# A change to a kernel

A Trainium2 kernel in raw Bass. Each change is traced through the code before it is run; then its result is given, and at the end why.

## The inputs

From the reference program:

~~~python
D_MODEL = 1024
BATCH = 1
SEQ = 512
DEPTH = 1
HEAD_DIM = 64
ROPE_THETA = 10000.0
RMS_EPS = 1e-6
NEG_INF = -1e30
Q_BLOCK = 64
A_HEADS = 8
IDX_HEADS = 8
IDX_DIM = 32
DSA_TOPK_MAX = 256
B_HEADS = 8
B_KV_HEADS = 2
B_GROUP = B_HEADS // B_KV_HEADS
CMP_LEN = 32
CMP_STRIDE = 16
CMP_HIDDEN = 128
SLC_LEN = 64
SLC_TOPN = 16
WINDOW = 512
N_GROUPS = 4
EXPERTS_PER_GROUP = 8
N_EXPERTS = N_GROUPS * EXPERTS_PER_GROUP
TOP_K_INNER = 2
D_EXPERT = 256
MOE_BLOCK = 256
IN_SPLITS = (A_HEADS * HEAD_DIM, HEAD_DIM, HEAD_DIM, IDX_HEADS * IDX_DIM, IDX_DIM, IDX_HEADS,
             B_HEADS * HEAD_DIM, 6 * B_KV_HEADS * HEAD_DIM, 3 * B_HEADS, D_MODEL, D_MODEL)
IN_WIDTH = sum(IN_SPLITS)
SPLIT_POINTS = tuple(int(v) for v in np.cumsum(IN_SPLITS)[:-1])
DEPTH_2 = 2
MIX_WIDTH = D_MODEL
ATT_WIDTH = MIX_WIDTH // 2
FOURIER_WIDTH = MIX_WIDTH - ATT_WIDTH
N_HEADS = 8
HEAD_DIM_2 = ATT_WIDTH // (2 * N_HEADS)
V_HEAD_DIM = 2 * HEAD_DIM_2
N_FGROUPS = 4
Q_BLOCK_2 = 128
def setup_inputs(seed=0):
    out = dict(first_inputs(seed))
    for name, value in second_inputs(seed + 1).items():
        if name != "x":
            out[name + "_2"] = value
    return out
def setup_inputs(seed=0):
    import zlib
    import numpy as np
    out = dict(_drawn_inputs(seed))
    spreads = {}
    factors = {'pe_k': 8.0,
     'b_group': 8.0,
     'b_expert': 8.0,
     'norm_final': 2.699,
     'ln_in_g_2': 5.126,
     'ln_in_b_2': 3.022,
     'subln_g_2': 38.45,
     'b_f_2': 34.529,
     'ln1_g_2': 3.953,
     'ln1_b_2': 3.587,
     'ln2_g_2': 3.871,
     'ln2_b_2': 10.131}
    for name, (base, spread) in spreads.items():
        noise = np.random.default_rng([zlib.crc32(name.encode()), seed]).standard_normal(out[name].shape)
        drawn = base * np.exp(spread * noise) if base else spread * noise
        out[name] = jnp.asarray(drawn.astype(out[name].dtype))
    for name, factor in factors.items():
        out[name] = (out[name] * factor).astype(out[name].dtype)
    return out
~~~

## The kernel

This version passes the check below. Parts that the changes do not touch are left out, as marked.

~~~python
from contextlib import ExitStack
import math
import numpy as np
import concourse.bass as bass
from concourse import mybir
F32 = mybir.dt.float32
F32R = mybir.dt.float32r
I32 = mybir.dt.int32
U32 = mybir.dt.uint32
ALU = mybir.AluOpType
ACT = mybir.ActivationFunctionType
AX = mybir.AxisListType.X
P = 128
S = 512
D = 1024
NT = S // P
# ... lines 17 to 35 left out
        self.pos = 0
# ... lines 37 to 58 left out
    def __init__(self, e, sem, n=0):
        self.e, self.sem, self.n = e, sem, n
    def wait(self, back=0):
        if self.n > back:
            self.e.wait_ge(self.sem, self.n - back)
    def inc(self, inst):
        inst.then_inc(self.sem, 1)
        self.n += 1
# ... lines 67 to 69 left out
    chunks, at, twins = [], {}, {}
    def add(name, w, kt, ks, cols, cw, rows="(k p) n -> p k n"):
# ... lines 72 to 112 left out
        loads.append((i, cells, max((held[c] for c in cells if c in held), default=None)))
# ... lines 114 to 119 left out
def halves_places(n, apart, whole):
    place, before, last, r = [], [], {}, 0
    for i in range(n):
# ... lines 123 to 128 left out
        place.append(s)
        before.append(last.get(s))
        last[s] = i
    return place, before
def build_program(nc, io):
    with ExitStack() as ctx:
        sems = {}
        goes_on = {
            "ya0": ("x0", 16), "ya1": ("x1", 16), "ya2": ("x2", 16), "ya3": ("x3", 16),
            "ya4": ("gs0", 80), "ya5": ("gs1", 80), "h22": ("gs0", 64), "h23": ("gs1", 64), "ya6": ("gs2", 64), "ya7": ("gs3", 64), "h20": ("gl0", 64), "h21": ("gl1", 64),
            "g2": ("g1", 16), "wf": ("g1", 32), "gF": ("pos", 16), "bf": ("pos", 32), "gL": ("pe", 32), "gO": ("pe", 64),
            "wr": ("w1k", 16), "sg": ("w1k", 48), "br": ("w1v", 16), "c1": ("w1v", 48), "x": ("invf", 16), "gD": ("invf", 32),
# ... lines 141 to 147 left out
            "n_s": ("cp_dup", 4), "n_h": ("cp_w2", 4), "n_l": ("cp_w1", 2), "spl_h": ("gns", 1), "spl": ("rt_sin", 2), "w_mm": ("pj_a", 10),
            "w_h": ("pj_v", 10), "w_l": ("gt_sig", 16), "uc_h": ("mc", 2), "uc_l": ("n1_xn", 4), "uf_h": ("cp2", 2), "uf_l": ("ptc", 2),
            "fold": ("cm", 4),
            "ff_s": ("tk", 99), "ff_u": ("rq_v", 0), "ff_h": ("cv", 10), "ff_l": ("ve0", 0),
        }
        products = [("pj", 15), ("gt", 8), ("mg", 8), ("wout", 6)]
# ... lines 154 to 160 left out
        def sem(name):
            name = goes_on.get(name, (name,))[0]
            if name not in sems:
                sems[name] = ctx.enter_context(nc.semaphore("s_" + name))
            return sems[name]
        def at(name, n=0):
            return sem(name), goes_on.get(name, (name, 0))[1] + n
        M = Memory(nc)
        ti = M.place(I32, 96)
        bank = [ctx.enter_context(nc.psum_tensor(f"b{i}", [P, 512], F32)) for i in range(8)]
# ... lines 171 to 173 left out
        chunks, CH, twins = weight_chunks(io)
# ... lines 175 to 195 left out
        PJ = M.f(4, 2240)
        RT = M.f(12, 128)
        RTr = [RT[:, i, :].rearrange("p (t d) -> p t d", t=4) for i in range(12)]
        SN, CS, NSN, NCS = RTr[4], RTr[5], RTr[6], RTr[7]
# ... lines 200 to 203 left out
        invf = M.f(32)
        posf = M.f(4)
        M8 = M.f(3, 8)
        GNS = M.f(4, 24)
        M.line()
        AT0 = M.pos
        TM = M.f(4, 1024)
        TM1 = M.pos
# ... lines 212 to 219 stand in the diff
        KQ = M.pos
        kI = M.r(512)
        qI = [M.r(512) for _ in range(2)]
        hI = [M.r(512) for _ in range(2)]
        RL = [TM[:, 2, 0:512], TM[:, 3, 0:512], TM[:, 2, 512:1024], TM[:, 3, 512:1024]]
# ... lines 225 to 240 left out
        M.pos = KQ
        KS = [M.f(512) for _ in range(3)]
        QS = [M.f(512) for _ in range(2)]
        M.pos = HT1
        QS.append(M.f(512))
        sm = M.f(3, 8)
        M.pos = TM1
# ... lines 248 to 252 left out
        M.pos = OAB
        OA = (M.r(4, 512), M.r(4, 512))
        OB = (M.r(4, 512), M.r(4, 512))
        M.pos = FX
# ... lines 257 to 262 left out
        M.pos = X1E
# ... lines 264 to 267 left out
        M.pos = X1E
        XTO = [(M.r(8, 128), M.r(8, 128)) for _ in range(2)]
        ATO = (M.r(2, 128), M.r(2, 128))
        M.pos = XN0
# ... lines 272 to 276 left out
        M.pos = HT0
# ... lines 278 to 283 left out
        M.pos = HT0 + 3072
# ... lines 285 to 310 left out
        M.pos = OW0
# ... lines 312 to 314 left out
        M.pos = ring0
# ... lines 316 to 318 left out
        M.pos = M.size - 3072
        gF, gL, bL = M.f(1024), M.f(1024), M.f(1024)
        M.pos = X1E
# ... lines 322 to 336 left out
        M.pos = LAY
# ... lines 338 to 355 left out
        M.pos = PT0
        c1, wf = M.f(256), M.f(512)
        M.pos = EE0 + 2048
        C1s, wfR = (M.r(256), M.r(256)), (M.r(512), M.r(512))
        M.pos = EE0
        gO, bO = M.f(1024), M.f(1024)
        M.pos = LAY
# ... lines 363 to 366 left out
        M.pos = UU0
        gD, bD = M.f(1024), M.f(1024)
        assert M.pos <= M.size
        M.pos = XS
        whi.append(M.r(1024))
        wlo.append(M.r(1024))
        EV = DUP
        Hs = X1
        def meet(e):
            met[e] = met.get(e, 0) + 4
            e.drain().then_inc(sem("meet"), 1)
            e.wait_ge(sem("meet"), met[e])
# ... lines 379 to 383 left out
        def load_chunks(e, first, end):
            for i, cells, before in LOADS:
                if not first <= i < end:
                    continue
                if before in WHOLE:
                    e.wait_ge(*at("w_used", before + 1))
                elif before is not None:
                    e.wait_ge(*at("w_lo", halved_by(before)))
                elif RING <= cells[0] < GAINS:
                    e.wait_ge(*at("w_used", CH["up0"]))
                elif GATED <= cells[0] < RING:
                    e.wait_ge(*at("mg_v", 40))
                elif cells[0] >= TAIL:
                    e.wait_ge(*at("w_used", CH["wout"]))
# ... lines 398 to 403 left out
        halved = {"hi": 0, "lo": 0}
        def hi_to(e, n):
            while halved["hi"] < n:
                i = halved["hi"]
                halved["hi"] += 1
                if i in WHOLE:
                    continue
                cell, of, n_landed = RX[i]
                e.wait_ge(*at(f"w_raw{of}", n_landed))
                if HB[i] is not None:
                    e.wait_ge(*at("w_used", HB[i] + 1))
                e.activation(flat(whi[HX[i]], i), flat(raw[cell], i), ACT.Copy).then_inc(sem("w_hi"), 1)
        def lo_to(e, n):
            while halved["lo"] < n:
                i = halved["lo"]
                halved["lo"] += 1
                if i in WHOLE:
                    continue
                e.wait_ge(*at("w_hi", halved_by(i)))
                e.tensor_tensor(flat(wlo[HX[i]], i), flat(raw[RX[i][0]], i), fr(flat(whi[HX[i]], i)), ALU.subtract).then_inc(sem("w_lo"), 1)
        def chunk(e, i):
            e.wait_ge(*at("w_lo", halved_by(i)))
            return view(whi[HX[i]], i), view(wlo[HX[i]], i)
# ... lines 427 to 430 left out
        def mm3(e, out, xh, xl, yh, yl, start, stop):
            e.matmul(out, xh, yh, start=start, stop=False, skip_group_check=True)
            e.matmul(out, xh, yl, start=False, stop=False, skip_group_check=True)
            return e.matmul(out, xl, yh, start=False, stop=stop, skip_group_check=True)
        def gemm_tail(e, name, units, xhi, xlo, banks, behind):
            w = [chunk(e, i) for i, _ in units]
            for t in range(NT):
                sl = slice(t * P, t * P + P)
                for n, (i, ks) in enumerate(units):
                    hi, lo = w[n]
                    for kk, k in enumerate(ks):
                        end = n == len(units) - 1 and kk == len(ks) - 1
                        m = mm3(e, bank[banks[t]][:, :], xhi[:, k, sl], xlo[:, k, sl], hi[:, kk, :], lo[:, kk, :], False, end)
                    if t == 3:
                        m.then_inc(sem("w_used"), 1)
# ... lines 446 to 455 stand in the diff
                        k = 2 * s + kk
                        for t in range(NT):
                            if k == 0:
                                free(e, j, t)
                            sl = slice(t * P, t * P + P)
                            m = mm3(e, bank[banks[j][t]][:, 0:width], xhi[:, k, sl], xlo[:, k, sl], hi[:, kk, :], lo[:, kk, :], k == 0, k == kt - 1)
                            if k == kt - 1 and t < 3:
                                m.then_inc(sem("mm_" + name), 1)
                    m.then_inc(sem("w_used"), 1)
                    if after:
                        after(e, j * (kt // 2) + s)
                if last:
                    ss = range(kt // 2 - last, kt // 2)
                    gemm_tail(e, name, [(c0 + j * (kt // 2) + s, (2 * s, 2 * s + 1)) for s in ss], xhi, xlo, banks[j], behind)
        def tok_done(e, name, c0, kt, j, t):
            if t < 3:
                e.wait_ge(*at("mm_" + name, 3 * j + t + 1))
            else:
                e.wait_ge(*at("w_used", c0 + (j + 1) * (kt // 2)))
        def gemm_feat(e, name, c0, xhi, xlo, kt, bs, free, after=None):
            for s in range(kt // 4):
                hi, lo = chunk(e, c0 + s)
                for kk in range(4):
                    k = 4 * s + kk
                    for f in range(2):
                        if k == 0:
                            free(e, f)
                        sl = slice(f * P, f * P + P)
                        m = mm3(e, bank[bs[f]][:, :], hi[:, kk, sl], lo[:, kk, sl], xhi[:, k, :], xlo[:, k, :], k == 0, k == kt - 1)
                        if k == kt - 1 and f == 0:
                            m.then_inc(sem("mm_" + name), 1)
                m.then_inc(sem("w_used"), 1)
                if after:
                    after(e, s)
        def feat_halves(e, name, c0, xhi, xlo, bs, u, amid):
            w = [chunk(e, c0), chunk(e, c0 + 1)]
            for half in range(2):
                c = slice(256 * half, 256 * half + 256)
                e.wait_ge(*at("tr_lo", 8 * u + 4 * half + 4))
                for f, k in [(f, k) for f in range(2) for k in range(8)] if half == 0 else [(f, k) for k in range(8) for f in range(2)]:
                    hi, lo = w[k // 4]
                    sl = slice(f * P, f * P + P)
                    m = mm3(e, bank[bs[f]][:, c], hi[:, k % 4, sl], lo[:, k % 4, sl], xhi[:, k, c], xlo[:, k, c], k == 0, k == 7)
# ... lines 499 to 502 left out
            m.then_inc(sem("w_used"), 2)
        def turn_pe(e, u, t, src, banks):
            for g in range(2):
                b = banks[2 * (t % 2) + g]
                if t > 1:
                    e.wait_ge(*(at("tr_lo", 8 * u + 2 * (t - 2) + g + 1) if u < 2 else at("tr_v", 8 * (u - 2) + 2 * (t - 2) + g + 1)))
                for k in range(4):
                    m = e.transpose(bank[b][:, k * P:k * P + P], src[:, (4 * g + k) * P:(4 * g + k + 1) * P], ident)
                m.then_inc(sem("tr_pe"), 1)
        def turn_act(e, u, t, hi, banks):
            for g in range(2):
                pv = bank[banks[2 * (t % 2) + g]][:, :].rearrange("p (k n) -> p k n", k=4)
                e.wait_ge(*at("tr_pe", 8 * u + 2 * t + g + 1))
                e.activation(hi[:, 4 * g:4 * g + 4, t * P:t * P + P], pv, ACT.Copy).then_inc(sem("tr_hi"), 1)
        def turn_dve(e, u, t, hi, lo, banks):
            for g in range(2):
                pv = bank[banks[2 * (t % 2) + g]][:, :].rearrange("p (k n) -> p k n", k=4)
                h, l = hi[:, 4 * g:4 * g + 4, t * P:t * P + P], lo[:, 4 * g:4 * g + 4, t * P:t * P + P]
                e.wait_ge(*at("tr_hi", 8 * u + 2 * t + g + 1))
                e.tensor_tensor(l, pv, fr(h), ALU.subtract).then_inc(sem("tr_lo"), 1)
        def gained_act(e, n, t, hi, banks):
            for g in range(2):
                e.wait_ge(*at("tr_pe", 8 * (n + 2) + 2 * t + g + 1))
                if g == 0:
                    e.wait_ge(*at("tr_lo", 8 * (n + 2) + 2 * t))
                for k in range(4):
                    m = e.activation(EV[g][:, k * P:k * P + P], bank[banks[2 * (t % 2) + g]][:, k * P:k * P + P], ACT.Identity,
# ... lines 530 to 536 left out
        def gained_lo(e, n, t, hi, lo):
            for g in (1, 0):
                h, l = hi[:, 4 * g:4 * g + 4, t * P:t * P + P], lo[:, 4 * g:4 * g + 4, t * P:t * P + P]
                e.wait_ge(*(at("tr_h1", 4 * n + t + 1) if g else at("tr_hi", 16 + 4 * n + t + 1)))
                e.tensor_tensor(l, EV[g].rearrange("p (k n) -> p k n", k=4), fr(h), ALU.subtract).then_inc(sem("tr_lo"), 1)
        def settle(e, n, t, g, b):
            e.wait_ge(*at("tr_pe", 8 * (n + 2) + 2 * t + 2))
# ... lines 544 to 547 left out
        def rms_square(e, u, t, x, st, scr):
            if u + t > 0:
                e.wait_ge(*at("rms_sq", SQUARES[u] + t))
            e.activation(scr, x[:, t, :], ACT.Square, accum_out=st[:, 8 + t:9 + t]).then_inc(sem("rms_sq"), 1)
# ... lines 552 to 589 left out
        def vector_layer_norm(e, n, before, hi, lo, chunk_to):
            for t in range(NT):
# ... lines 592 to 596 left out
                if t > 0:
                    gained_lo(e, n, t - 1, hi, lo)
                if t == 2:
                    lo_to(e, chunk_to)
            gained_hi(e, n, 3, hi)
            gained_lo(e, n, 3, hi, lo)
        def scalar_layer_norm(e, n, hi, banks, chunk_to):
            for t in range(NT):
                if t > 0:
                    gained_act(e, n, t - 1, hi, banks)
                if t == 2:
                    hi_to(e, chunk_to)
                ln_apply(e, n, t)
            gained_act(e, n, 3, hi, banks)
        def turns(e, n, banks):
            def one(t):
                e.wait_ge(*at("ln_ap", 4 * n + t + 1))
                turn_pe(e, n + 2, t, Hs[:, t, :], banks)
# ... lines 615 to 630 left out
            for p0, p1, col in ((64, 128, 0), (32, 64, 1), (64, 96, 2)):
                c.wait()
                c.inc(e.memset(mneg[p0:p1, col:col + 1], -1.0))
            c.wait()
            c.inc(e.memset(eps[:, 0:1], -0.5))
# ... lines 636 to 655 stand in the diff
                    rms_mean(e, 0, i - 1, st1)
                if 0 <= i - 2 < 4:
                    t = i - 2
# ... lines 659 to 682 stand in the diff
        C2 = float(np.frombuffer(np.uint32(np.frombuffer(np.float32(C2).tobytes(), np.uint32)[0] & 0xFFFFF000).tobytes(), np.float32)[0])
        C3 = float(np.float32(2 * math.pi - 6.28125 - C2))
        def proj_out(e, j, t):
            dst, src = PJ[:, t, 448 * j:448 * j + 448], bank[PJB[j][t]][:, 0:448]
            tok_done(e, "pj", CH["proj"], 8, j, t)
            if t % 2:
                e.tensor_copy(dst, src).then_inc(sem("pj_v"), 1)
            else:
                e.activation(dst, src, ACT.Copy).then_inc(sem("pj_a"), 1)
# ... lines 692 to 707 left out
        def ix_cols(h):
            return PJ[:, :, KI:KI + 32] if h < 0 else PJ[:, :, QI + 32 * h:QI + 32 * h + 32]
# ... lines 710 to 719 left out
        def tensor_index(e, i):
# ... lines 721 to 729 left out
            for h in ix_pairs(i - 2):
# ... lines 731 to 735 left out
                for t in range(NT):
# ... lines 737 to 752 left out
        def vector_index(e, i):
            if i == -1:
                proj_landed(e, 3)
                e.wait_ge(*at("rt", 22))
                c = Chain(e, *at("ix_rope"))
                rope(e, c, PJ[:, :, KI:KI + 32], 1, 16, CS[:, :, 0:32:2], SN[:, :, 0:32:2], TM)
                rope(e, c, PJ[:, :, QI:QI + 256], 8, 16, CS[:, :, 0:32:2], SN[:, :, 0:32:2], TM)
            for h in ix_pairs(i - 4):
                for qt in (1, 2, 3) if h >= 0 else ():
                    n = 3 * h + qt - 1
                    w = (qt + 1) * P
                    wcol = PJ[:, qt, WI + h:WI + h + 1]
# ... lines 765 to 783 left out
        WA = [AC[:, q, 0:(q + 2) * P] for q in range(3)]
        WB = [TM[:, q, 0:(q + 2) * P] for q in range(3)]
        def vector_topk(e, r):
            src, dst = (WA, WB) if r % 2 == 0 else (WB, WA)
# ... lines 788 to 796 left out
            for q in range(3) if r < 16 else ():
                e.wait_ge(*at("tk", 6 * r + q + 1))
                e.match_replace(dst[q], M8[:, q, :], src[q], -3e38).then_inc(sem("tk"), 1)
        def gpsimd_compress(e, s):
            for kvh in range(2):
                q, col = 2 * s + kvh, KVB + 128 * s + 64 * kvh
                e.wait_ge(*(at("ix_tr", 9) if s == 0 else at("cp_tr", q - 1)))
                doubled(e, q % 2, PJ[:, :, col:col + 64], 64, 2).then_inc(sem("cp_dup"), 1)
# ... lines 805 to 871 left out
        def tensor_queries(e, pr):
# ... lines 873 to 876 left out
            for t in range(NT):
                m = e.transpose(bank[pr % 2][:, t * P:t * P + P], PJ[:, t, QB + P * pr:QB + P * pr + P], ident)
# ... lines 879 to 884 left out
        def tensor_block_scores(e, pr):
            e.wait_ge(*at("cq_n", pr + 1))
            e.wait_ge(*at("cp_k", 4))
            for t in range(NT):
# ... lines 889 to 892 left out
        def tensor_block_turn(e):
            e.wait_ge(*at("cv", 10))
            e.wait_ge(*at("cq_n", 4))
            for kvh in range(2):
                for t in range(NT):
# ... lines 898 to 917 left out
        def vector_block_scores(e):
# ... lines 919 to 922 left out
            for t in range(NT):
# ... lines 924 to 947 left out
        def tensor_proj(e):
            def free(e, j, t):
                if j in PJ_BEFORE:
                    b = PJ_BEFORE[j]
                    e.wait_ge(*at("pj_v" if t % 2 else "pj_a", 2 * b + t // 2 + 1))
# ... lines 953 to 959 stand in the diff
                        e.wait_ge(*at("pj_v" if f else "pj_a", 9 + fp))
                    else:
                        e.wait_ge(*at("gt_sig", 2 * (fp - 2) + f + 1))
                def after_feat(e, s, fp=fp):
                    u = 2 * fp + s
# ... lines 965 to 978 left out
                        tensor_block_scores(e, 2)
                        tensor_block_scores(e, 3)
                    elif u == 9:
                        tensor_block_turn(e)
                    elif u in (14, 15):
# ... lines 984 to 997 stand in the diff
                if u in IX:
                    scalar_index(e, IX[u])
            e.dma_start(W1[0], io["w1_k"].rearrange("(j p) c -> p j c", p=P)).then_inc(sem("w1k"), 16)
            e.dma_start(W1[1], io["w1_v"].rearrange("(j p) c -> p j c", p=P)).then_inc(sem("w1v"), 16)
            e.dma_start(w2[:, 0, :], io["w2_k"]).then_inc(sem("w2"), 16)
# ... lines 1003 to 1007 left out
            for u in range(16):
                hi_to(e, min(c0 + u + HL, c0 + 16))
                if u % 2 == 1:
                    for f in range(2):
# ... lines 1012 to 1014 left out
                        else:
                            e.wait_ge(*at("w_used", c0 + u + 1))
# ... lines 1017 to 1023 left out
                elif u == 1:
                    proj_landed(e, 5)
                    e.activation(GNS, PJ[:, :, GB:GB + 24], ACT.Sigmoid).then_inc(sem("gns"), 1)
# ... lines 1027 to 1030 left out
                elif u in (4, 5):
                    scalar_queries(e, 2 * u - 8)
                    scalar_queries(e, 2 * u - 7)
                elif u == 7:
                    scalar_block_exp(e)
# ... lines 1036 to 1051 stand in the diff
                c.inc(e.tensor_scalar(r1, r1, 12582912.0, None, ALU.add))
                c.wait()
                c.inc(e.tensor_scalar(r1, r1, -12582912.0, None, ALU.add))
                c.wait()
                c.inc(e.scalar_tensor_tensor(out=dst, in0=r1, scalar=-6.28125, in1=RT[:, 0, :], op0=ALU.mult, op1=ALU.add))
                c.wait()
                c.inc(e.scalar_tensor_tensor(out=dst, in0=r1, scalar=-C2, in1=dst, op0=ALU.mult, op1=ALU.add))
                c.wait()
                c.inc(e.scalar_tensor_tensor(out=dst, in0=r1, scalar=-C3, in1=dst, op0=ALU.mult, op1=ALU.add))
                c.wait()
# ... lines 1062 to 1072 stand in the diff
                if u in IX:
                    vector_index(e, IX[u])
            c0 = CH["gates"]
            for u in range(16):
                lo_to(e, min(c0 + u + HL, c0 + 16))
# ... lines 1078 to 1083 left out
        def gpsimd_proj(e):
# ... lines 1085 to 1091 left out
            e.wait_ge(*at("rt", 22))
# ... lines 1093 to 1097 left out
            for col, nh, cs, sn in ((QA, 4, NCS, NSN), (QA + 256, 4, NCS, NSN), (KA, 1, CS, SN), (KVB + 256, 2, CS, SN), (KVB + 512, 2, CS, SN)):
                rope(e, c, PJ[:, :, col:col + 64 * nh], nh, 32, cs, sn, TG)
            e.wait_ge(*at("cq_tr", 4))
            for col in (QB, QB + 256):
                rope(e, c, PJ[:, :, col:col + 256], 4, 32, NCS, NSN, TG)
# ... lines 1103 to 1107 left out
        for r in range(4):
            for br_ in range(2):
                branches.append((4 + r, 1 + 2 * (r // 2) + br_, 4 + r, br_ == 0, br_ == 1, (r // 2, r % 2) if br_ == 0 else None, (1 + br_) * 8 + 2 * r))
# ... lines 1111 to 1124 left out
        def att_dup(e, n):
# ... lines 1126 to 1128 left out
            doubled(e, n % 2, PJ[:, :, c:c + 64], 64, 2).then_inc(sem("aq_dup"), 1)
        def att_turn(e, p):
# ... lines 1131 to 1143 left out
            for t in range(NT):
                x = dup_tile(n % 2, 64, 2, t) if k == "kv" else PJ[:, t, c:c + P]
# ... lines 1146 to 1158 left out
        def att_pv(e, k):
            b, qt, w, x = att_tile(k)
            _, kv, pr, first, last, cmp_, _ = branches[b]
# ... lines 1162 to 1293 left out
        def tensor_merge(e):
            c0 = CH["branch"]
            for i in range(4):
                o = 4 * (i % 2)
                def free(e, f, i=i, x=1):
# ... lines 1299 to 1305 left out
            def behind(t):
# ... lines 1307 to 1312 left out
        def scalar_merge(e):
# ... lines 1314 to 1328 left out
            e.dma_start(X1, xv).then_inc(sem("x"), 16)
            e.dma_start(g2, io["norm_ffn"].partition_broadcast(P)).then_inc(sem("g2"), 16)
            e.dma_start(wg, io["w_group"].rearrange("(p k) n -> p k n", p=P)).then_inc(sem("wr"), 16)
            e.dma_start(we, io["w_expert"].rearrange("(p k) n -> p k n", p=P)).then_inc(sem("wr"), 16)
            e.dma_start(br[:, 0:4], io["b_group"].partition_broadcast(P)).then_inc(sem("br"), 16)
            e.dma_start(br[:, 4:36], io["b_expert"].partition_broadcast(P)).then_inc(sem("br"), 16)
            hi_to(e, CH["wout"] + 8)
        def vector_merge(e):
            c0 = CH["branch"]
            for i in range(4):
# ... lines 1339 to 1342 left out
                for f in range(2):
                    k = 2 * i + f
                    c = Chain(e, *at("mg_v", 5 * k))
                    e.wait_ge(*(at("mm_mg", 2 * i + 1) if f == 0 else at("w_used", c0 + 2 * i + 1)))
                    c.inc(e.tensor_tensor(MM[f][:, 0, :], bank[o + f][:, :], g[:, f, :], ALU.mult))
                    e.wait_ge(*(at("mm_mg", 2 * i + 2) if f == 0 else at("w_used", c0 + 2 * i + 2)))
# ... lines 1349 to 1374 left out
        def scalar_normed_turn(e, t):
            e.wait_ge(*at("tr_pe", 8 + 2 * t + 1))
# ... lines 1377 to 1379 left out
        def vector_normed_turn(e, t):
            e.wait_ge(*at("tr_pe", 8 + 2 * t + 2))
            if t > 1:
                e.wait_ge(*at("lg_mm", t - 1))
            e.tensor_copy(H2T[t % 2][:, 4:8, :], bank[2 * (t % 2) + 1][:, :].rearrange("p (k n) -> p k n", k=4)).then_inc(sem("tr_lo"), 2)
        def tensor_normed_turn(e, t):
            e.wait_ge(*at("n2_x", 4 + t + 1))
            for g in range(2):
                b = 2 * (t % 2) + g
                if t > 1:
                    e.wait_ge(*at(("tr_hi", "tr_lo")[g], 8 + 2 * (t - 1)))
                for k in range(4):
                    m = e.transpose(bank[b][:, k * P:k * P + P], XN2[t][:, (4 * g + k) * P:(4 * g + k + 1) * P], ident)
                m.then_inc(sem("tr_pe"), 1)
        def tensor_logits(e, t):
            e.wait_ge(*at("tr_hi", 8 + 2 * t + 2))
            e.wait_ge(*at("tr_lo", 8 + 2 * t + 2))
# ... lines 1397 to 1410 left out
        def normed(e, t):
            e.wait_ge(*at("rms_rs", 4 + t + 1))
            e.wait_ge(*at("tr_pe", 8 + 2 * t + 2))
# ... lines 1414 to 1640 left out
        def gpsimd_route(e):
# ... lines 1642 to 1654 left out
            e.iota(ti[:, 48:56], pattern=[[1, 8]], base=0, channel_multiplier=8).then_inc(sem("rt_io"), 1)
            e.iota(ti[:, 56:58], pattern=[[P, 2]], base=0, channel_multiplier=1).then_inc(sem("rt_io"), 1)
# ... lines 1657 to 1695 left out
        def tensor_experts(e):
# ... lines 1697 to 1706 left out
            def gate_up(c, s):
# ... lines 1708 to 1718 left out
                m.then_inc(sem("w_used"), 1)
# ... lines 1720 to 1729 left out
            def down(c):
# ... lines 1731 to 1736 left out
                for f in range(2):
# ... lines 1738 to 1741 left out
                    m.then_inc(sem("w_used"), 1)
# ... lines 1743 to 1759 left out
        def scalar_experts(e):
            def tokens(c):
# ... lines 1762 to 1764 left out
                if c >= 2:
                    e.wait_ge(*at("w_used", CH[f"up{c - 2}"] + 4))
                e.activation(XT[i], pv, ACT.Copy).then_inc(sem("mo_th"), 1)
            tokens(0)
            for c in range(NEXP + 1):
                if c > 0:
                    e.wait_ge(*at("mo_at", c))
                    if c >= 3:
                        e.wait_ge(*at("w_used", CH[f"down{c - 3}"] + 2))
                    e.activation(AT[(c - 1) % 2], bank[6][:, 0:2 * CAP].rearrange("p (k n) -> p k n", k=2), ACT.Copy).then_inc(sem("mo_ah"), 1)
                if c < NEXP:
                    i = c % 2
                    e.wait_ge(*at("w_used", CH[f"up{c}"] + 4))
# ... lines 1778 to 1782 left out
                if c > 0:
                    d, i = c - 1, (c - 1) % 2
                    e.wait_ge(*at("w_used", CH[f"down{d}"] + 2))
# ... lines 1786 to 1789 left out
            e.wait_ge(*at("w_used", CH["mix0"]))
            e.dma_start(gF, io["norm_final"].partition_broadcast(P)).then_inc(sem("gF"), 16)
            e.dma_start(gL, io["ln_in_g_2"].partition_broadcast(P)).then_inc(sem("gL"), 16)
            e.dma_start(bL, io["ln_in_b_2"].partition_broadcast(P)).then_inc(sem("gL"), 16)
# ... lines 1794 to 1839 left out
        def over(e, body):
# ... lines 1841 to 1843 left out
            many = e.value_load(ti[0:1, 60:61], min_val=0, max_val=NOVER)
# ... lines 1845 to 1853 left out
            meet(e)
        def tensor_over(e, j):
            hi, lo = XTO[j % 2]
# ... lines 1857 to 1862 left out
            for s in range(6):
                e.wait_ge(*at("ov_wl", 6 * j + s + 1))
                wh, wl = [over_view(x, s) for x in OWR[s % 2]]
                if s < 4:
                    for kk in range(2):
                        k = 2 * s + kk
                        m = mm3(e, bank[0][:, :], hi[:, k, :], lo[:, k, :], wh[:, kk, :], wl[:, kk, :], k == 0, k == 7)
# ... lines 1870 to 1876 left out
                if s >= 4:
                    f = s - 4
                    for n in range(2):
                        cs_ = slice(512 * n, 512 * n + 512)
                        m = mm3(e, bank[2 + n][:, :], ATO[0][:, f, :], ATO[1][:, f, :], wh[:, 0, cs_], wl[:, 0, cs_], f == 0, f == 1)
# ... lines 1882 to 1913 left out
        def gpsimd_over(e, j):
            c = NEXP + j
            e.indirect_dma_start(XG[0], None, H2, table(0, P, c), bounds_check=S - 1, oob_is_err=False).then_inc(sem("ov_in"), 16)
            for s in range(6):
                if s >= 2:
                    e.wait_ge(*at("ov_wl", 6 * j + s - 1))
                if s < 4:
                    for kk in range(2):
                        k = 2 * s + kk
                        e.indirect_dma_start(OW[s % 2][:, kk, :], None, wg_rows,
                                             bass.IndirectOffsetOnAxis(OIi[:, j, k:k + 1].bitcast(U32), 0)).then_inc(sem(f"ov_w{s % 2}"), 16)
                else:
                    e.indirect_dma_start(OW[s % 2].rearrange("p a b -> p (a b)"), None, wd_rows,
                                         bass.IndirectOffsetOnAxis(OIi[:, j, 4 + s:5 + s].bitcast(U32), 0)).then_inc(sem(f"ov_w{s % 2}"), 16)
# ... lines 1928 to 1934 stand in the diff
            def turn(t):
                e.wait_ge(*at("ln_ap", t + 1))
                turn_pe(e, 2, t, X1[:, t, :], B03)
            turn(0)
            turn(1)
            feat_halves(e, "fh0", CH["mix0"], NHhi, NHlo, (4, 5), 2, lambda f: turn(2 + f))
            meet(e)
        def scalar_final(e):
            for t in range(NT):
                e.dma_start(YA[2 * t], Y2[t * P:t * P + P, :]).then_inc(sem(f"ya{2 * t}"), 16)
            e.dma_start(LNT, io["c_lnT"]).then_inc(sem("lnT"), 16)
            hi_to(e, CH["mix0"] + HL)
            for i in range(12):
                if 0 <= i - 2 < 4:
                    e.wait_ge(*at("f_sum", i - 1))
                    rms_square(e, 2, i - 2, X1, st3, scr3)
                if 0 <= i - 6 < 4:
                    ln_apply(e, 0, i - 6)
                if 0 <= i - 8 < 4:
                    if i == 8:
                        e.wait_ge(*at("lnT", 16))
                    gained_act(e, 0, i - 8, NHhi, B03)
            hi_to(e, CH["mix0"] + 1 + HL)
            meet(e)
        def vector_final(e):
            lo_to(e, CH["mix0"] + HL)
# ... lines 1961 to 1981 left out
            lo_to(e, CH["mix0"] + 1 + HL)
            meet(e)
        def gpsimd_final(e):
# ... lines 1985 to 1993 left out
            meet(e)
# ... lines 1995 to 2025 left out
        def job_done(e, l, j):
            if j in by_used:
                e.wait_ge(*at("w_used", CH[f"mix{l}"] + by_used[j]))
# ... lines 2029 to 2046 left out
        def block_job(e, l, j, halfway):
# ... lines 2048 to 2051 left out
            for tt in range(2 if kind == "V" else 1):
                for s in range(2):
                    if (tt if kind == "V" else s) == 1 and (kind != "V" or s == 0):
                        halfway()
                    hi, lo = chunk(e, c0 + s)
                    for kk in range(4):
                        k = 4 * s + kk
                        if kind == "V":
                            sl = slice((2 * (n % 2) + tt) * P, (2 * (n % 2) + tt) * P + P)
                            m = mm3(e, o[:, 256 * tt:256 * tt + 256], NHhi[:, k, sl], NHlo[:, k, sl], hi[:, kk, :], lo[:, kk, :], k == 0, k == 7)
                        else:
                            sl = slice((n % 2) * P, (n % 2) * P + P)
                            m = mm3(e, o[:, :], hi[:, kk, sl], lo[:, kk, sl], NHhi[:, k, :], NHlo[:, k, :], k == 0, k == 7)
                    if not first and s == 0 and (kind != "V" or tt == 1):
                        m.then_inc(sem("w_used"), 1)
            return m
        def tensor_job(e, l, j, s=0, halfway=no_wait):
# ... lines 2069 to 2078 left out
            elif kind == "C":
                e.wait_ge(*at("uf_l", 4 * l + n + 1))
                for i in range(4):
                    sl = slice(i * P, i * P + P)
                    w = [x[:, i // 2, n * P:n * P + P] for x in WC]
                    m = mm3(e, o[:, sl], UF[0][:, n, sl], UF[1][:, n, sl], w[0], w[1], True, True)
            elif kind == "D":
                job_left(e, l, f"C{n}")
                for i in range(4):
                    if i % 2 == 0:
                        hi, lo = chunk(e, CH[f"dft{l}"] + i // 2)
                    sl = slice(i * P, i * P + P)
# ... lines 2091 to 2099 left out
            if j in by_used:
                m.then_inc(sem("w_used"), 2 if kind == "D" else 1)
# ... lines 2102 to 2202 left out
        def tensor_mixer(e, l):
# ... lines 2204 to 2206 left out
            for cs in range(2):
                e.wait_ge(*at("qk0_l", 4 * l + cs + 1))
                mm3(e, bank[4 + cs][:, :], C1s[0][:, cs * P:cs * P + P], C1s[1][:, cs * P:cs * P + P], wfR[0], wfR[1], True, True).then_inc(sem("w_mm"), 1)
# ... lines 2210 to 2223 left out
        def q0_done(e, l, x):
            if x == 0:
                e.wait_ge(*at(f"mm_fh{l}", 1))
            elif x == 1:
                e.wait_ge(*at("w_used", CH[f"mix{l}"] + 2))
            elif x == 2:
                e.wait_ge(*at(f"mm_k{l}", 1))
            else:
                e.wait_ge(*at("w_used", CH[f"mix{l}"] + 4))
        def scalar_mixer(e, l):
# ... lines 2234 to 2236 left out
            e.dma_start(LPm, io["lam_params_2"][l].partition_broadcast(P)).then_inc(sem("lp"), 16)
# ... lines 2238 to 2257 left out
            for s in range(NST + 3):
# ... lines 2259 to 2261 left out
                if 12 <= s < 16:
                    g = s - 12
                    e.wait_ge(*at("fold", 4 * (4 * l + g) + 4))
# ... lines 2265 to 2418 left out
        def tensor_wo(e, l):
            c0 = CH[f"wo{l}"]
            def wo_chunk(n):
                j, k0 = n // 4, WO_K[n % 4]
                hi, lo = chunk(e, c0 + n)
                for kk in range(2):
# ... lines 2425 to 2429 left out
                    for t in range(NT):
                        sl = slice(t * P, t * P + P)
# ... lines 2432 to 2434 left out
                m.then_inc(sem("w_used"), 1)
# ... lines 2436 to 2447 left out
            behind, amid = turns(e, 1 + 2 * l, B47)
# ... lines 2449 to 2451 left out
        def scalar_wo(e, l):
# ... lines 2453 to 2457 left out
            e.dma_start(gO, io["ln1_g_2"][l:l + 1, :].rearrange("a n -> (a n)").partition_broadcast(P)).then_inc(sem("gO"), 16)
            e.dma_start(bO, io["ln1_b_2"][l:l + 1, :].rearrange("a n -> (a n)").partition_broadcast(P)).then_inc(sem("gO"), 16)
# ... lines 2460 to 2464 left out
        def residual(e, name, c0, kt, j, t, banks):
# ... lines 2466 to 2469 left out
            e.scalar_tensor_tensor(out=d, in0=d, scalar=ALPHA, in1=bank[banks[t]][:, :], op0=ALU.mult, op1=ALU.add).then_inc(sem("res_" + name), 1)
# ... lines 2471 to 2489 left out
        def tensor_ffn(e, l):
# ... lines 2491 to 2504 left out
            behind, amid = turns(e, 2, B03) if l == 0 else (no_wait, no_wait)
# ... lines 2506 to 2509 left out
        def scalar_ffn(e, l):
            e.dma_start(gD, io["ln2_g_2"][l:l + 1, :].rearrange("a n -> (a n)").partition_broadcast(P)).then_inc(sem("gD"), 16)
            e.dma_start(bD, io["ln2_b_2"][l:l + 1, :].rearrange("a n -> (a n)").partition_broadcast(P)).then_inc(sem("gD"), 16)
            for i in range(11):
                o, c0 = 4 * (i % 2), CH[f"gu{l}"] + 4 * i
                hi_to(e, c0 + 1 + HL)
                for f in range(2):
                    n = 22 * l + 2 * i + f
                    if f == 1:
                        e.wait_ge(*at("w_used", c0 + 2))
# ... lines 2520 to 2538 left out
        def vector_ffn(e, l):
            for i in range(11):
                o, c0 = 4 * (i % 2), CH[f"gu{l}"] + 4 * i
                lo_to(e, c0 + 3 + HL)
                for f in range(2):
                    n = 22 * l + 2 * i + f
                    e.wait_ge(*(at(f"mm_up{l}", i + 1) if f == 0 else at("w_used", c0 + 4)))
# ... lines 2546 to 2558 left out
            last = lambda e, t: residual(e, f"dn{l}", c0, 22, 1, t, B47)
# ... lines 2560 to 2589 left out
        def sync_out(e):
# ... lines 2591 to 2595 left out
            e.wait_ge(*at("out", 16 * NT))
# ... lines 2597 to 2697 left out
    io = {n: nc.dram_tensor("in_" + n, a.shape, mybir.dt.from_np(a.dtype), kind="ExternalInput").ap() for n, a in arrays.items()}
# ... lines 2699 to 2702 left out
~~~

## The check

Each version is built for the chip and then run in the instruction-level simulator with its race detector on. The run must end, and the outputs must be finite and agree with the reference within bounds. A version can fail by a data race, a semaphore race, a deadlock, NaN or inf, wrong values, a read of memory that it has not written, or a refusal by the build. The simulator fills memory that was never written with NaN and refuses most reads of bytes that still belong to an earlier tile.

## Change 1, to the kernel above

~~~diff
--- before.py
+++ after.py
@@ -212,8 +212,8 @@
         HThi, HTlo = M.r(8, 512), M.r(8, 512)
         HT1 = M.pos
         X = M.f(4, 1024)
-        XN1 = [PJ[:, 0, 0:1024], PJ[:, 1, 0:1024]]
-        g1, scr1 = PJ[:, 2, 0:1024], PJ[:, 3, 0:1024]
+        XN1 = [PJ[:, t, 0:1024] for t in range(4)]
+        g1, scr1 = PJ[:, 0, 1024:2048], PJ[:, 1, 1024:2048]
         st1 = M.f(16)
         M.pos = HT1
         AC = M.f(3, 512)
@@ -446,10 +446,10 @@
                 if t < 3:
                     m.then_inc(sem("mm_" + name), 1)
                 behind(t)
-        def gemm_tok(e, name, c0, xhi, xlo, kt, width, banks, free, after=None, tail=0, behind=None):
+        def gemm_tok(e, name, c0, xhi, xlo, kt, width, banks, free, after=None, tail=0, behind=None, head=0):
             for j in range(len(banks)):
                 last = tail if j == len(banks) - 1 else 0
-                for s in range(kt // 2 - last):
+                for s in range(0 if j else head, kt // 2 - last):
                     i = c0 + j * (kt // 2) + s
                     hi, lo = chunk(e, i)
                     for kk in range(2):
@@ -636,20 +636,22 @@
         xv = io["x"].rearrange("(t p) n -> p t n", p=P)
         B03 = (0, 1, 2, 3)
         B47 = (4, 5, 6, 7)
+        HEAD = 3
         def sync_norm1(e):
+            for t in (0, 2):
+                e.dma_start(X[:, t, :], xv[:, t, :]).then_inc(sem(f"x{t}"), 16)
+        def scalar_norm1(e):
+            e.dma_start(g1, io["norm_mix"].partition_broadcast(P)).then_inc(sem("g1"), 16)
             for t in (1, 3):
                 e.dma_start(X[:, t, :], xv[:, t, :]).then_inc(sem(f"x{t}"), 16)
-        def scalar_norm1(e):
-            for t in (0, 2):
-                e.dma_start(X[:, t, :], xv[:, t, :]).then_inc(sem(f"x{t}"), 16)
-            e.dma_start(g1, io["norm_mix"].partition_broadcast(P)).then_inc(sem("g1"), 16)
-            for i in range(8):
-                if i < 4:
-                    e.wait_ge(*at(f"x{i}", 16))
-                    rms_square(e, 0, i, X, st1, scr1)
-                if 0 <= i - 4:
-                    turn_act(e, 0, i - 4, HThi, B03)
-            meet(e)
+            e.dma_start(ti[:, 0:4], io["c_pos"]).then_inc(sem("pos"), 16)
+            e.dma_start(invf, io["c_invf"]).then_inc(sem("invf"), 16)
+            for t in range(NT):
+                e.wait_ge(*at(f"x{t}", 16))
+                rms_square(e, 0, t, X, st1, scr1)
+            for t in range(NT):
+                turn_act(e, 0, t, HThi, B47)
+                hi_to(e, (1, HEAD, HEAD, HEAD)[t])
         def vector_norm1(e):
             for i in range(8):
                 if 0 <= i - 1 < 4:
@@ -659,24 +661,36 @@
                     e.wait_ge(*at("rms_rs", t + 1))
                     if t == 0:
                         e.wait_ge(*at("g1", 16))
-                    if t > 1:
-                        e.wait_ge(*at("tr_pe", 2 * (t - 2) + 2))
-                    e.scalar_tensor_tensor(out=XN1[t % 2], in0=X[:, t, :], scalar=st1[:, t:t + 1], in1=g1,
+                    e.scalar_tensor_tensor(out=XN1[t], in0=X[:, t, :], scalar=st1[:, t:t + 1], in1=g1,
                                            op0=ALU.mult, op1=ALU.mult).then_inc(sem("n1_xn"), 1)
-                if 0 <= i - 4:
-                    turn_dve(e, 0, i - 4, HThi, HTlo, B03)
-            meet(e)
+                if 0 <= i - 3 < 4:
+                    turn_dve(e, 0, i - 3, HThi, HTlo, B47)
+                    lo_to(e, (1, HEAD, HEAD, HEAD)[i - 3])
         def gpsimd_norm1(e):
             e.wait_ge(*at("const", 8))
             for t in range(NT):
                 rms_root(e, 0, t, st1)
-            meet(e)
         def tensor_norm1(e):
             e.wait_ge(*at("const", 8))
+            w = []
+            def first_products(t):
+                e.wait_ge(*at("tr_lo", 2 * t + 2))
+                sl = slice(t * P, t * P + P)
+                for s in range(HEAD):
+                    if t == 0:
+                        w.append(chunk(e, CH["proj"] + s))
+                    hi, lo = w[s]
+                    for kk in range(2):
+                        k = 2 * s + kk
+                        m = mm3(e, bank[PJB[0][t]][:, 0:448], HThi[:, k, sl], HTlo[:, k, sl], hi[:, kk, :], lo[:, kk, :], k == 0, False)
+                    if t == 3:
+                        m.then_inc(sem("w_used"), 1)
             for t in range(NT):
                 e.wait_ge(*at("n1_xn", t + 1))
-                turn_pe(e, 0, t, XN1[t % 2], B03)
-            meet(e)
+                turn_pe(e, 0, t, XN1[t], B47)
+                if t > 0:
+                    first_products(t - 1)
+            first_products(3)
         PJB = [B03, B47, B03, B47, B47]
         PJ_BEFORE = {2: 0, 3: 1, 4: 3}
         C2 = float(np.float32(2 * math.pi - 6.28125))
@@ -953,7 +967,7 @@
             def after(e, u):
                 if u in IX:
                     tensor_index(e, IX[u])
-            gemm_tok(e, "pj", CH["proj"], HThi, HTlo, 8, 448, PJB, free, after)
+            gemm_tok(e, "pj", CH["proj"], HThi, HTlo, 8, 448, PJB, free, after, head=HEAD)
             for fp in range(8):
                 def free_feat(e, f, fp=fp):
                     if fp < 2:
@@ -984,14 +998,12 @@
                         att_turn(e, u - 14)
                 gemm_feat(e, "gt", CH["gates"] + 2 * fp, HThi, HTlo, 8, ((4, 5), (6, 7))[fp % 2], free_feat, after_feat)
         def scalar_proj(e):
-            e.dma_start(ti[:, 0:4], io["c_pos"]).then_inc(sem("pos"), 16)
-            e.dma_start(invf, io["c_invf"]).then_inc(sem("invf"), 16)
-            hi_to(e, 3)
-            e.wait_ge(*at("rt", 21))
-            e.activation(RT[:, 4, :], RT[:, 2, :], ACT.Sin).then_inc(sem("rt_sin"), 1)
-            e.activation(RT[:, 5, :], RT[:, 3, :], ACT.Sin).then_inc(sem("rt_sin"), 1)
             for u in range(20):
                 hi_to(e, u + HL)
+                if u == 8:
+                    e.wait_ge(*at("rt", 21))
+                    e.activation(RT[:, 4, :], RT[:, 2, :], ACT.Sin).then_inc(sem("rt_sin"), 1)
+                    e.activation(RT[:, 5, :], RT[:, 3, :], ACT.Sin).then_inc(sem("rt_sin"), 1)
                 if u % 4 == 3:
                     proj_out(e, u // 4, 0)
                     proj_out(e, u // 4, 2)
@@ -1036,16 +1048,16 @@
                 elif u == 9:
                     scalar_block_turn(e)
         def vector_proj(e):
-            lo_to(e, 1)
             c = Chain(e, *at("rt"))
-            e.wait_ge(*at("pos", 16))
-            c.inc(e.tensor_copy(posf, ti[:, 0:4]))
-            e.wait_ge(*at("invf", 16))
-            for t in range(NT):
-                c.wait()
-                c.inc(e.tensor_scalar(RTr[0][:, t, :], invf, posf[:, t:t + 1], None, ALU.mult))
+            def angles():
+                e.wait_ge(*at("pos", 16))
+                c.inc(e.tensor_copy(posf, ti[:, 0:4]))
+                e.wait_ge(*at("invf", 16))
+                for t in range(NT):
+                    c.wait()
+                    c.inc(e.tensor_scalar(RTr[0][:, t, :], invf, posf[:, t:t + 1], None, ALU.mult))
             r1 = RT[:, 1, :]
-            for dst, off, add in ((RT[:, 2, :], 0.0, 0.0), (RT[:, 3, :], 0.25, math.pi / 2)):
+            def fold(dst, off, add):
                 c.wait()
                 c.inc(e.tensor_scalar(r1, RT[:, 0, :], 1.0 / (2 * math.pi), off, ALU.mult, ALU.add))
                 c.wait()
@@ -1062,11 +1074,17 @@
                 c.inc(e.tensor_scalar(dst, dst, add, 3.1415925, ALU.add, ALU.min))
                 c.wait()
                 c.inc(e.tensor_scalar(dst, dst, -3.1415925, None, ALU.max))
-            lo_to(e, 3)
-            e.wait_ge(*at("rt_sin", 2))
-            c.inc(e.tensor_scalar(RT[:, 6:8, :], RT[:, 4:6, :], -0.125, None, ALU.mult))
             for u in range(20):
                 lo_to(e, u + HL)
+                if u == 4:
+                    angles()
+                elif u == 5:
+                    fold(RT[:, 2, :], 0.0, 0.0)
+                elif u == 6:
+                    fold(RT[:, 3, :], 0.25, math.pi / 2)
+                elif u == 8:
+                    e.wait_ge(*at("rt_sin", 2))
+                    c.inc(e.tensor_scalar(RT[:, 6:8, :], RT[:, 4:6, :], -0.125, None, ALU.mult))
                 if u % 4 == 3:
                     proj_out(e, u // 4, 1)
                     proj_out(e, u // 4, 3)
@@ -1928,7 +1946,7 @@
             e.wait_ge(*at("ov_y", 2 * j + 2))
             e.indirect_dma_start(Y2, table(1, P, c), YS[0][:, :], None, bounds_check=2 * S - 1, oob_is_err=False).then_inc(sem("ov_out"), 16)
         def sync_final(e):
-            e.wait_ge(*at("meet", 16))
+            e.wait_ge(*at("meet", 12))
             for t in range(NT):
                 e.dma_start(YA[2 * t + 1], Y2[S + t * P:S + t * P + P, :]).then_inc(sem(f"ya{2 * t + 1}"), 16)
         def tensor_final(e):
~~~

### Trace

1. The diff, hunk by hunk.
   - `XN1` becomes four rows `PJ[:, t, 0:1024]`. `g1` and `scr1` move to `PJ[:, 0, 1024:2048]` and `PJ[:, 1, 1024:2048]`.
   - `gemm_tok` gets `head`, which skips the first chunks of j = 0.
   - The x loads swap queues: rows 0, 2 on sync and 1, 3 on scalar, semaphores x0..x3. g1, `ti[:, 0:4]` and `invf` load early.
   - Scalar, vector, gpsimd and tensor lose their meet in norm1. Turns use B47, and `hi_to`/`lo_to` reach chunk 3 there.
   - `tensor_norm1` runs `first_products` into banks 0..3.
   - `tensor_proj` passes `head=HEAD`. The sines move to u = 8 on scalar; angles and folds move to u = 4, 5, 6 on vector, and the -0.125 scale to u = 8.
   - `sync_final` waits for meet 12.

2. Space and rows. `PJ` is `M.f(4, 2240)`, so columns 0:2048 fit each row. XN1 holds 0:1024, g1 and scr1 hold 1024:2048 of rows 0 and 1. All are disjoint.

3. Does anything need the removed `tr_pe` wait before writing XN1? Each t now has its own row, written once and read once by `turn_pe`. The reuse that the wait guarded no longer exists.

4. Can `proj_out` overwrite XN1, g1 or scr1 too early? `proj_out(0, t)` writes columns 0:448 after `mm_pj` t+1, or `w_used` 4 for t = 3. Those increments follow all 16 groups of four transposes on TensorE, where the Trainium skill's TensorE page says matmuls start and complete in program order. Columns from 1024 are reached at j = 2 (896:1344). By then XN1 of t = 3 was made, so the vector reads of g1 are done. The squares into scr1 precede the means that lead to `rms_rs`, so that path is ordered as well.

5. PSUM. Transposes t = 0 use banks 4, 5; t = 1 uses 6, 7; t = 2 returns to 4, 5 after `tr_lo` 1 and 2. `turn_dve` waits `tr_hi` before reading, so scalar and vector never share a bank at once. Products for t use bank t of B03, a disjoint set. When j = 1 starts on banks 4..7 it has no `free` wait, but `first_products(3)` has waited `tr_lo` 8, after the last reader.

6. Accumulation. `first_products(t)` runs k = 0..5 in bank t, with start at k = 0 only and stop False. `gemm_tok` with head 3 takes s = 3, k = 6, 7, start False, stop at 7. No other group starts in banks 0..3 between. The sum is complete, eight k values.

7. Counting `w_used`. At t = 3, s = 0, 1, 2 each increment once, giving 1, 2, 3; s = 3 in `gemm_tok` gives 4. `tok_done` for j = 0, t = 3 waits CH["proj"] + 4, which matches. `after` is skipped for u = 0, 1, 2. `IX` is defined out of sight, but index work begins with `proj_landed(e, 3)`, so it cannot start there.

8. Deadlock in the new loop? TensorE: turn 0, turn 1, then `first_products(0)`, waiting `tr_lo` 2 and `w_lo` 1, 2, 3. Vector: i = 3 does xn 1, `turn_dve(0)`, `lo_to(1)`; i = 4 does xn 2, `turn_dve(1)`, `lo_to(3)`. `turn_dve(1)` needs `tr_pe` 4, issued before the products. Scalar does `turn_act(1)` then `hi_to(3)`. Turn 2 needs xn 3, issued at i = 4. The last trip i = 6 turns t = 3; i = 7 does nothing. No cycle among these.

9. The halved slots: does chunk 2 need chunk 0 freed? If `HB[2]` were 0, scalar would wait `w_used` 1, which comes only at t = 3, and the engines would lock. `HB`, the first `whi` places, `HL` and XS are left out. The waits `hi_to(c0 + 1 + HL)` before `w_used` c0 + 2 fit a ring of HL places, and the old code halved three chunks before its loops. The printed lines show no fault, but do not settle it.

10. Operands. `first_products` uses `HThi[:, k, sl]` after `tr_lo` 2t + 2, which covers both groups, all eight k, of column t. `tr_lo` implies `tr_hi`. Chunk 0's views are kept in `w` and not overwritten until `w_used`, raised at t = 3 by the last reader.

11. The rotation chain. Angles give 1 + 4 = 5; each fold has eight increments, so 5 + 16 = 21. Scalar waits `rt` 21 at u = 8; the vector finishes that at u = 6. Between, `proj_out` at u = 7 needs only chunks to 7, halved already by both. Vector then waits `rt_sin` 2 and makes `rt` 22. Scalar calls `hi_to(8 + HL)` before its wait, so the vector's `lo_to(8 + HL)` is served. The consumers `vector_index` and the gpsimd rope wait `rt` 22.

12. What the meet carried. Constants: vector gets them through `rms_rs` from gpsimd, which waited `const` 8; scalar through `tr_pe` from TensorE, which also waited. The early DMA into `ti[:, 0:4]` could clash only with a constant-building use of those words, in lines left out. The opening of `gpsimd_proj` is also left out; its rope waits `rt` 22. X's region is reused by index work, which comes after all of XN1 was consumed.

13. Semaphores. Four engines drop one meet each, so 16 becomes 12, and `met` tracks relative counts. x0 is raised by sync and later, as ya0, by scalar; scalar itself waited x0 16. x1 is raised by scalar, and ya1 by sync after meet 12, which follows scalar's wait. The shared counts stay ordered, and nothing printed increments them between.

14. The riskiest new access is the product phase holding three halved chunks while banks 4..7 still turn. `tr_lo` 2t + 2 and `w_lo` close its data side, and `tr_lo` 8 closes the bank reuse. What remains is the unseen slot count and the unseen use of `ti`. The forecast is that the version passes.

Verdict before the run: it passes the check (chance of passing: 77 in 100).

### Result

The version passed the check.

## Why change 1 passed

A near version deadlocked:

~~~text
DeadlockException: Deadlock detected!
simulate(): machine quiescent with 36 timeline(s) still parked — deadlock:
  core 0 I-14543: parked on SemWait { wait: SyncWait { sync_type: semaphore, id: 157, ant_name: Some("s_tr_pe"), wait_mode: sem_ge_imm, wait_value: Some(5), wait_reg: None }, receive_overhead_ns: 8 }
  core 0 I-17933: parked on SemWait { wait: SyncWait { sync_type: semaphore, id: 205, ant_name: Some("s_tr_hi"), wait_mode: sem_ge_imm, wait_value: Some(5), wait_reg: None }, receive_overhead_ns: 7 }
[cut]
~~~

From that version to this one:

~~~diff
--- before.py
+++ after.py
@@ -652,11 +652,10 @@
             for t in range(NT):
                 turn_act(e, 0, t, HThi, B47)
-                if t < HEAD:
-                    hi_to(e, t + 1)
+                hi_to(e, (1, HEAD, HEAD, HEAD)[t])
         def vector_norm1(e):
-            for i in range(6):
+            for i in range(8):
                 if 0 <= i - 1 < 4:
                     rms_mean(e, 0, i - 1, st1)
-                if 0 <= i - 2:
+                if 0 <= i - 2 < 4:
                     t = i - 2
                     e.wait_ge(*at("rms_rs", t + 1))
@@ -665,8 +664,7 @@
                     e.scalar_tensor_tensor(out=XN1[t], in0=X[:, t, :], scalar=st1[:, t:t + 1], in1=g1,
                                            op0=ALU.mult, op1=ALU.mult).then_inc(sem("n1_xn"), 1)
-            for t in range(NT):
-                turn_dve(e, 0, t, HThi, HTlo, B47)
-                if t < HEAD:
-                    lo_to(e, t + 1)
+                if 0 <= i - 3 < 4:
+                    turn_dve(e, 0, i - 3, HThi, HTlo, B47)
+                    lo_to(e, (1, HEAD, HEAD, HEAD)[i - 3])
         def gpsimd_norm1(e):
             e.wait_ge(*at("const", 8))
~~~

The place most easily broken is the cycle TensorE, ScalarE, VectorE. `tensor_norm1` issues turns 0 and 1, then `first_products(0)`, which at t = 0 calls `chunk` for all three head chunks and so waits for `w_lo` of the third before turn 2 is issued. Everything it needs must therefore be queued on ScalarE and VectorE before their work on turn 2. The tuple `(1, HEAD, HEAD, HEAD)` does this: `hi_to` reaches 3 right after `turn_act(1)`, and `lo_to` reaches 3 right after `turn_dve(1)`.

The near version asked for only `t + 1` chunks after turn t. After turn 1 two were halved; the third stood behind `turn_act(2)` and `turn_dve(2)`. Those wait `tr_pe` 5 and `tr_hi` 5, the two parked values in the message. `tr_pe` 5 comes only from turn 2, which sits behind `first_products(0)`. TensorE's own park is in the cut part, so it is inferred from the code. Interleaving the vector loop is not what removes the cycle: the old order already made all four XN1 rows before its turns.

The deciding rule comes from the code: each engine passes its waits in program order, so work cannot stand behind a wait that depends on it.

On a chip. No chip run of this version is shown, and a pass in the simulator leaves that open.

The trace in hindsight. The forecast was right. Step 8 decided it: it ran the three engines and placed `hi_to(3)` after turn 1 and `lo_to(3)` beside `turn_dve(1)`, before turn 2. Step 4 is false in "all 16 groups of four transposes": four turns of two groups make 8 groups, 32 transposes; its ordering argument stands. Steps 7, 9 and 12 leaned on left-out lines (`IX`, the slots in `HB`, the uses of `ti`). The result settles that no slot wait locks the head in the simulator, and that the early load into `ti` raised no race there. Step 14 named the product phase holding three chunks, but credited only the data waits, while the placement found in step 8 is what keeps it alive.

To carry over. When TensorE work that waits on several prepared chunks is moved between turns, check that the other engines queue every one of those chunks before their first wait on the next turn, not one chunk per turn.
